# A change to a kernel

A Trainium2 kernel in raw Bass. Each change is traced through the code before it is run; then its result is given, and at the end why.

## The inputs

From the reference program:

~~~python
D_MODEL = 1024
BATCH = 1
SEQ = 512
DEPTH = 2
NSA_HEADS = 8
NSA_KV_HEADS = 2
NSA_GROUP = NSA_HEADS // NSA_KV_HEADS
HEAD_DIM = 64
ROPE_DIMS = HEAD_DIM // 4
ROPE_THETA = 500000.0
CMP_BLOCK = 32
CMP_STRIDE = 16
CMP_HIDDEN = 2 * HEAD_DIM
SLC_BLOCK = 64
SLC_TOPK = 16
WINDOW = 512
Q_BLOCK = 128
SLC_Q_CHUNK = 32
NSA_WIDTH = NSA_HEADS * HEAD_DIM
KV_WIDTH = NSA_KV_HEADS * HEAD_DIM
S5_WIDTH = 256
S5_GROUP_CH = 16
S5_GROUPS = S5_WIDTH // S5_GROUP_CH
S5_STATE = 64
N_BRANCHES = 2
N_EXPERT_GROUPS = 4
EXPERTS_PER_GROUP = 8
N_EXPERTS = N_EXPERT_GROUPS * EXPERTS_PER_GROUP
EXPERT_TOP_K = 2
EXPERT_FF = 512
MOE_BLOCK = 128
RMS_EPS = 1e-6
NEG_BIG = -1e30
IN_COLS = NSA_WIDTH + 6 * KV_WIDTH + 3 * NSA_HEADS + S5_WIDTH + N_BRANCHES * D_MODEL
kernel_name = 'hybrid_nsa_s5_hiermoe_trunk'
~~~

The reference program's inputs, by name, type and shape:

~~~text
x: float32 [1, 512, 1024]
positions: int32 [1, 512]
norm_mix: float32 [2, 1024]
norm_ffn: float32 [2, 1024]
w_in: float32 [2, 1024, 3608]
q_gain: float32 [2, 64]
k_gain: float32 [2, 64]
cmp_k_pos: float32 [2, 32, 64]
cmp_k_w1: float32 [2, 2048, 128]
cmp_k_w2: float32 [2, 128, 64]
cmp_v_pos: float32 [2, 32, 64]
cmp_v_w1: float32 [2, 2048, 128]
cmp_v_w2: float32 [2, 128, 64]
s5_a_re: float32 [2, 16, 64]
s5_a_im: float32 [2, 16, 64]
s5_log_dt: float32 [2, 16]
s5_b_re: float32 [2, 16, 64, 16]
s5_b_im: float32 [2, 16, 64, 16]
s5_c_re: float32 [2, 16, 16, 64]
s5_c_im: float32 [2, 16, 16, 64]
s5_d: float32 [2, 256]
s5_glu: float32 [2, 256, 512]
proj_nsa: float32 [2, 512, 1024]
proj_s5: float32 [2, 256, 1024]
w_out: float32 [2, 1024, 1024]
router_group: float32 [2, 1024, 4]
router_group_bias: float32 [2, 4]
router_expert: float32 [2, 1024, 32]
router_expert_bias: float32 [2, 32]
expert_gate: float32 [2, 32, 1024, 512]
expert_up: float32 [2, 32, 1024, 512]
expert_down: float32 [2, 32, 512, 1024]
~~~

## The kernel

This version passes the check below. Parts that the changes do not touch are left out, as marked.

~~~python
from contextlib import ExitStack
import itertools
import numpy as np
import concourse.bass as bass
from concourse import mybir
F32 = mybir.dt.float32
I32 = mybir.dt.int32
BF16 = mybir.dt.bfloat16
ALU = mybir.AluOpType
ACT = mybir.ActivationFunctionType
AX = mybir.AxisListType
P = 128
D = 1024
S = 512
NT = S // P
# ... lines 16 to 18 left out
KVH = 2
GRP = HEADS // KVH
DH = 64
HALF = 8
NCMP = 31
CSTR = 16
# ... lines 25 to 27 left out
S5L = 4
S5J = S // S5L
CH = 2 * SCH
NE = 32
FF = 512
# ... lines 33 to 39 left out
SCALE = DH ** -0.5
# ... lines 41 to 56 left out
FAST = 8 - PLAIN
C_FAST = 5 + PLAIN
RING_AT = [0, 1, 2] + [3, 3] + [3, 2] + [0, 2] * (FAST // 2) + [1, 0, 2]
def chunk_before(c):
    if c == C_FAST + FAST:
        return c - 2
    return max((i for i in range(c) if RING_AT[i] == RING_AT[c]), default=None)
# ... lines 64 to 75 stand in the diff
    FILL += [("z", m), ("fast", 14 + m)]
FILL += [("fast", g) for g in range(18, len(PRODUCTS) // 2)]
FIDX = {g: i for i, g in enumerate(FILL)}
def fill_cost(g):
    return 2 * KD if g[0] == "gate" else 4 if g[0] == "z" else KD
FILLED = 2 * PLAIN + 2
FILL_AHEAD = sum(fill_cost(g) for g in FILL[:FILLED])
# ... lines 83 to 109 left out
def head_cols(i):
    return slice((NCMP + 1) * i, (NCMP + 1) * (i + 1))
# ... lines 112 to 115 left out
def trunk(nc, a, out):
    with ExitStack() as ctx:
# ... lines 118 to 120 left out
        def sem(name, part="mix"):
            s = ctx.enter_context(nc.semaphore(name))
            if part:
                sems[part].append(s)
            return s
        x = sb("x", [P, NT, D])
        h = sb("h", [P, NT, D])
        hT = sb("hT", [P, KD, S])
# ... lines 129 to 134 left out
        def view(at_kb, *shape):
            n = int(np.prod(shape))
            v = arena[:, int(at_kb * KB):int(at_kb * KB) + n]
            names = "abcd"[:len(shape)]
            if len(shape) == 1:
                return v
            return v.rearrange(f"p ({' '.join(names)}) -> p {' '.join(names)}", **dict(zip(names, shape)))
# ... lines 142 to 160 left out
        hid = view(104.25, FF)
# ... lines 162 to 165 left out
        share_b = spare_slot[:, NT * P:2 * NT * P].rearrange("p (t c) -> p t c", t=NT)
        diag = spare_slot[:, 3 * NT * P:3 * NT * P + 2 * P].rearrange("p (k c) -> p k c", k=2)
        shareT = spare_slot[:, 2 * NT * P:3 * NT * P].rearrange("p (t c) -> p t c", t=NT)
        ring = [view(8 * i, KD * CW) for i in range(NRING)]
        fast_w = [view(16 * i, KD, CW) for i in range(2)]
        fast_s = [[view(16 * i + 8 + 2 * k, KD // 2, P) for k in range(3)] for i in range(2)]
        gates = view(32, 16, S)
# ... lines 173 to 179 stand in the diff
        oT = view(100, GRP, S)
        lb = view(100, 2, NST, S5L, CH)
        qn = [view(126 + 2 * t, 512) for t in range(2)] + [view(100 + 2 * t, 512) for t in range(2)]
        s5x = view(100, 2, NST, S5J)
        s5in = view(32, 2, NST, P)
        s5out = view(40, 2, NST, S5L, CH)
        s5w = [view(48 + 4 * i, NST, S5J) for i in range(4)]
        c_rows = view(108, 2, 2, DH)
        kcraw, kcn = (view(108 + i / 2, P) for i in range(2))
        vcs = view(126, 2, P)
# ... lines 190 to 195 stand in the diff
        zval, zsig = (view(114 + 4 * i, 2, S) for i in range(2))
        gT = view(122, 2, S)
        sq = view(122, D)
        spare = spare_slot
        w_glu = spare[:, D:2 * D].rearrange("p (k n) -> p k n", k=2)
        bbt = spare[:, 2 * D:2 * D + 512].rearrange("p (i t c) -> p i t c", i=4, t=NST)
        sbm = spare[:, 2 * D + 512:2 * D + 768].rearrange("p (i t c) -> p i t c", i=2, t=NST)
        toep = spare[:, 0:D].rearrange("p (t i c) -> p t i c", t=NST, i=S5L)
# ... lines 204 to 206 left out
        fast_p = [spare[:, 2432 + S * i:2432 + S * i + S] for i in range(2)]
# ... lines 208 to 216 left out
        ident = sb("ident", [P, P])
        causal = h[:, 0, 0:P]
        before = h[:, 2, 0:P]
# ... lines 220 to 225 left out
        cmpmask = h[:, 1, 0:NT * (NCMP + 1)].rearrange("p (t c) -> p t c", t=NT)
# ... lines 227 to 229 left out
        cmpmask_h = sb("cmpmask_h", [P, NT, NCMP + 1], BF16)
# ... lines 231 to 242 left out
        q_gain = sb("q_gain", [P, DH])
        k_gain = sb("k_gain", [P, DH])
        cpos = sb("cpos", [P, 2, CSTR])
# ... lines 246 to 252 left out
        pw = sb("pw", [P, 3, NST, S5L + 1])
# ... lines 254 to 257 left out
        hb = sb("hb", [P, 2])
# ... lines 259 to 271 left out
        MAXR = S // CAP
        x_rows = nc.dram_tensor("x_rows", (S, D + NROOT), F32, kind="Internal").ap()
        y_rows = nc.dram_tensor("y_rows", (2 * S, D), F32, kind="Internal").ap()
        cnt = sb("cnt", [P, 13])
        rounds = sb("rounds", [P, 2], I32)
        bank = ctx.enter_context(nc.psum_tensor("bank", [P, 8, 512], F32))
# ... lines 278 to 295 left out
        mix_in = sem("mix_in")
# ... lines 297 to 302 left out
        pj_done = sem("pj_done")
        pj_evac = sem("pj_evac")
# ... lines 305 to 314 left out
        states_ready = sem("states_ready")
# ... lines 316 to 320 left out
        half_sum = sem("half_sum")
        w_sums = sem("w_sums")
        h_sums = sem("h_sums")
        gate_ready = sem("gate_ready")
        gsig_ready = sem("gsig_ready")
        qk_mean = sem("qk_mean")
        qk_root = sem("qk_root")
# ... lines 328 to 335 stand in the diff
        exp_done = sem("exp_done")
        p_ready = sem("p_ready")
        tr_done = sem("tr_done")
        evac_act = sem("evac_act")
        evac_dve = sem("evac_dve")
        pv_done = sem("pv_done")
        o_evac = sem("o_evac")
# ... lines 343 to 386 left out
        act_chain = sem("act_chain")
# ... lines 388 to 392 left out
        N_MIX_IN = 16 * (4 + 2 + 2 + 1)
        N_DVE_CONST = 5
        def last_use(c):
            if c < 3:
                return pj_done, GIDX[("tok", c + 2, NT - 1)] + 1
            if c < 5:
                return pj_done, GIDX[[("u", 1), ("vc", 0)][c - 3]] + 1
# ... lines 400 to 405 left out
        EARLY, LATE = slice(0, S // 2), slice(S // 2, S)
# ... lines 407 to 453 left out
        def _(pool):
# ... lines 455 to 459 left out
            step(pool.memset(ident[:, :], 0.0))
# ... lines 461 to 467 left out
            step(pool.affine_select(out=ident[:, :], in_=ident[:, :], compare_op=ALU.not_equal, fill=1.0,
                                    base=0, pattern=[[-1, P]], channel_multiplier=1))
            step(pool.affine_select(out=causal[:, :], in_=causal[:, :], compare_op=ALU.is_ge, fill=BIG,
                                    base=0, pattern=[[-1, P]], channel_multiplier=1))
            step(pool.affine_select(out=before[:, :], in_=before[:, :], compare_op=ALU.is_gt, fill=0.0,
                                    base=0, pattern=[[1, P]], channel_multiplier=-1))
            step(pool.affine_select(out=cmpmask[:, :, :], in_=cmpmask[:, :, :], compare_op=ALU.is_ge, fill=BIG,
                                    base=-(CBLK - 1), pattern=[[P, NT], [-CSTR, NCMP + 1]], channel_multiplier=1))
            step(pool.affine_select(out=some[:, :], in_=some[:, :], compare_op=ALU.is_ge, fill=0.0,
# ... lines 477 to 480 left out
            step(pool.tensor_copy(ident_h[:, :], ident[:, :]))
            step(pool.tensor_copy(causal_h[:, :], causal[:, :]))
            step(pool.tensor_copy(cmpmask_h[:, :, :], cmpmask[:, :, :]))
            step(pool.tensor_copy(before_h[:, :], before[:, :]))
            step(pool.tensor_copy(iota_f[:, :], iota_i))
            step(pool.tensor_copy(row_f[:, :, :], row_i))
            assert n[0] == N_POOL
# ... lines 488 to 499 stand in the diff
                def add(out_, x1, x2):
                    return pool.tensor_tensor(out=out_, in0=x1, in1=x2, op=ALU.add)
                def half_sums(j, n):
                    m = fast_gates(j)
                    first, second = gates[:, m, :], gates[:, m + 1, :]
                    i = product_at(j, n)
# ... lines 506 to 509 left out
                    elif n in (4, 5):
# ... lines 511 to 513 left out
                    elif n == 2:
                        r = add(first[:, EARLY], product(j, 1), p)
                    elif n == 7:
                        r = add(second[:, LATE], first[:, LATE], p)
                    elif n == 4:
                        r = add(second[:, EARLY], second[:, LATE], p)
                    elif n == 5:
# ... lines 521 to 529 left out
                def weight_sum(j, n):
# ... lines 531 to 533 left out
                        pool.wait_ge(ring_in[RING_AT[c]], ring_count(c))
                    if n in (2, 4):
                        pool.wait_ge(w_sums, 4 * j + n - 1)
                    if n == 4:
                        pool.wait_ge(w_sums, 4 * j + 2)
                    out_, x1, x2, op = {1: ("s1", "a21", "a22", ALU.add), 2: ("s2", "s1", "a11", ALU.subtract),
                                        3: ("s3", "a11", "a21", ALU.subtract), 4: ("s4", "a12", "s2", ALU.subtract)}[n]
# ... lines 541 to 546 stand in the diff
                        if n in (6, 7, 5, 3) and j + 1 < FAST:
                            weight_sum(j + 1, (6, 7, 5, 3).index(n) + 1)
                def gather(idx):
                    pool.indirect_dma_start(xrow, None, x_rows[:, :], bass.IndirectOffsetOnAxis(ap=idx, axis=0),
                                            bounds_check=S - 1, oob_is_err=False).then_inc(rows_in, 16)
                def scatter(idx):
                    pool.indirect_dma_start(y_rows[:, :], bass.IndirectOffsetOnAxis(ap=idx, axis=0), yslot, None,
                                            bounds_check=2 * S - 1, oob_is_err=False).then_inc(y_out, 16)
# ... lines 555 to 590 left out
        def _(sp):
            sp.dma_start(x[:, 0, :], a["x"][0][0:P, :]).then_inc(x_tile[0], 16)
            with sp.Fori(0, DEPTH) as l:
                def small(s, dst, src):
                    sp.dma_start(dst, src, allow_slow_non_contiguous=True).then_inc(s, 16)
                def weights(c):
# ... lines 597 to 600 left out
                    if name == "proj_nsa":
                        src = lay(name, l)[:, col:col + n].rearrange("(j g d) n -> j d g n", j=KVH, g=GRP)
                        for j in range(KVH):
                            for g in range(GRP):
                                sp.dma_start(dst[DH * j:DH * j + DH, g, :], src[j, :, g, :]).then_inc(ring_in[RING_AT[c]], 16)
# ... lines 606 to 619 left out
                for g in range(2):
                    small(s5_in, sa[DH * g:DH * g + DH, 2, :], dts[g:g + 1, :].broadcast_to([DH, NST]))
# ... lines 622 to 630 left out
                for i, c in enumerate("kv"):
                    for m in range(0, CSTR, 8):
                        small(mix_in, w1[:, i, m:m + 8, :],
                              lay(f"cmp_{c}_w1", l).rearrange("(m p) n -> p m n", p=P)[:, m:m + 8, :])
                    small(mix_in, cpos[:, i, :], lay(f"cmp_{c}_pos", l).rearrange("(m e) d -> (e d) m", e=2))
                    small(mix_in, w2[:, i, :], lay(f"cmp_{c}_w2", l))
# ... lines 637 to 642 left out
                small(mix_in, w_glu, lay("s5_glu", l).rearrange("(k p) n -> p k n", p=P))
# ... lines 644 to 711 left out
        def _(pe):
# ... lines 713 to 715 left out
            def turn(t):
                pe.wait_ge(norm["mix", "h"], t + 1)
                for q in range(2):
# ... lines 719 to 721 left out
                    for k in range(4):
                        m = pe.transpose(bank[:, 4 + i % 4, P * k:P * k + P],
                                         h[:, t, P * (4 * q + k):P * (4 * q + k) + P], ident[:, :])
                    m.then_inc(norm["mix", "tr"], 1)
            def mm(dst, pairs, tap=None):
                for i, (w, m) in enumerate(pairs):
                    r = pe.matmul(dst, w, m, start=(i == 0), stop=(i == len(pairs) - 1))
                    if tap is not None and i >= len(pairs) - 4:
                        s5_step(("s5k", tap + i - (len(pairs) - 4)))
                return r
            filled = [0, 0]
            def fast_product(j, n, k):
                if n == 1 and k == 0:
                    chunk(C_FAST + j)
                elif n == 6 and k == 0:
                    pe.wait_ge(h_sums, 2)
                    pe.wait_ge(w_sums, 4 * j + 2)
                elif n == 7 and k == 0:
                    pe.wait_ge(h_sums, 4)
                    pe.wait_ge(w_sums, 4 * j + 3)
                elif n == 3 and k == 0:
# ... lines 743 to 749 left out
            def fill(cost):
                while cost > 0 and filled[0] < len(FILL):
                    i, k = filled
                    kind, m = FILL[i]
                    if k == 0 and i:
                        pe.wait_ge(fill_evac, i)
                    if kind == "fast":
                        r = fast_product(*PRODUCTS[2 * m + k // (KD // 2)], k % (KD // 2))
                        each = 1
                    else:
                        if kind == "gate":
                            w = chunk(5 + GATES.index(m) // 2)
                            lhs, rhs, n = w[:, k, P * (m % 2):P * (m % 2) + P], hT[:, k, :], KD
                        else:
                            pe.wait_ge(gelu_done, 2)
                            lhs, rhs, n = w_glu[:, k, P * m:P * m + P], gT[:, k, :], 2
                        r = pe.matmul(bank[:, FB, :], lhs, rhs, start=(k == 0), stop=(k == n - 1))
                        each = 2
                    last = (k + 1) * each == fill_cost(FILL[i])
                    if last:
                        r.then_inc(fill_done, 1)
                    filled[:] = [i + 1, 0] if last else [i, k + 1]
                    cost -= each
            def group(g, tap=None):
                i = GIDX[g]
                if i >= NBANK:
                    pe.wait_ge(pj_evac, i - NBANK + 1)
                b = bank[:, i % NBANK, :]
                kind = g[0]
                if kind == "tok" and g[1] == 2:
                    pe.wait_ge(norm["mix", "hT"], 2 * g[2] + 2)
                if kind == "u":
                    w = chunk(3)
                    r = mm(b, [(w[:, k, P * g[1]:P * g[1] + P], hT[:, k, :]) for k in range(KD)])
                elif kind in ("kc", "vc"):
                    w = chunk(4)
                    o = P * (kind == "vc")
                    r = mm(b, [(w[:, k, o:o + P], hT[:, k, :]) for k in range(KD)], tap)
                elif kind == "tok" and g[1] == 5:
                    pe.wait_ge(last_in, 16)
                    r = mm(b[:, 0:CW + 24], [(hT[:, k, P * g[2]:P * g[2] + P], w_last[:, k, :]) for k in range(KD)])
                elif kind == "tok":
                    w = chunk(g[1] - 2)
                    r = mm(b[:, 0:CW], [(hT[:, k, P * g[2]:P * g[2] + P], w[:, k, :]) for k in range(KD)], tap)
# ... lines 794 to 823 stand in the diff
                    for k in range(GRP):
                        r = pe.transpose(b[:, P * k:P * k + P], qn[t][:, P * k:P * k + P], ident[:, :])
                elif kind == "tk":
                    t = g[1]
                    for k in range(2):
                        o = 512 + 256 * k
                        r = pe.transpose(b[:, P * k:P * k + P], raw[:, t, o:o + P], ident[:, :])
                elif kind == "tkc":
                    pe.wait_ge(kcn_ready, 1)
                    r = pe.transpose(b[:, 0:NCMP], kcn[0:NCMP, :], ident[0:NCMP, 0:NCMP])
                r.then_inc(pj_done, 1)
            def s5_step(g):
                kind = g[0]
                if kind == "s5c":
                    pe.wait_ge(c_placed, 2)
                    for i in range(2):
                        for k in range(2):
                            c = P * (2 * i + k)
                            r = pe.transpose(bank[:, S5B, c:c + P], scm[:, i, k, :], ident[:, :])
                    r.then_inc(s5_tr, 1)
                elif kind == "s5l":
                    pe.wait_ge(lb_ready, 1)
                    pe.wait_ge(s5_mat, 2)
                    for i in range(2):
                        for k in range(2):
                            for j in range(4):
                                r = pe.transpose(bank[:, S5B + 2 * i + k, P * j:P * j + P],
                                                 lb[:, i, 4 * k + j, :, :].rearrange("p a b -> p (a b)"), ident[:, :])
                            r.then_inc(s5_tr, 1)
                elif kind == "s5k":
# ... lines 854 to 862 left out
                elif kind == "s5v":
                    pe.wait_ge(s5_mat, 6)
                    pe.wait_ge(taps_ready, 10)
                    pe.wait_ge(pj_evac, GIDX[("u", 1)] + 1)
                    for i in range(2):
                        for t in range(NST):
# ... lines 869 to 872 left out
                            fill(2)
                else:
                    pe.wait_ge(states_ready, 2)
                    for k, i in [(s // S5L, s % S5L) for s in range(g[1], g[2])]:
                        cols = slice(S5J * i, S5J * i + S5J)
                        for part in range(3):
                            for j in range(4):
                                t = 4 * k + j
                                w = toep[:, t, i, :] if part == 0 else s5out[:, part - 1, t, i, :]
                                m = us5[:, t, :] if part == 0 else s5x[:, part - 1, t, :]
                                r = pe.matmul(bank[CH * j:CH * j + CH, S5B + k, cols], w, m,
# ... lines 884 to 890 stand in the diff
                nk = NCMP if br == CMPB else P * (qt + 1)
                if br == CMPB:
                    if n:
                        pe.wait_ge(exp_done, 4 * (n - 1) + 1)
                    for g in range(2):
                        pe.matmul(bank[:, 0, 64 * g:64 * g + 64], qT[:, 2 * gp + g, P * qt:P * qt + P],
                                  kcT.rearrange("p j c -> p (j c)"), start=(g == 0), stop=False)
                    pe.matmul(bank[:, 0, 0:P].rearrange("p (i c) -> p i c", i=4), ident_h[:, :],
                              cmpmask_h[:, qt, :].unsqueeze(1).broadcast_to([P, 4, NCMP + 1]), start=False, stop=True)                        .then_inc(score_done, 4)
                    return
                keys = kT[:, br - 1, 0:nk]
                for i in range(4):
                    g, j = 2 * gp + i // 2, i % 2
                    pe.wait_ge(exp_done, 4 * n if UNITS[n - 1][2] == CMPB and i == 0 else 4 * (n - 1) + i + 1)
                    rows = slice(DH * j, DH * j + DH)
# ... lines 906 to 909 left out
            def values(n):
# ... lines 911 to 914 left out
                def turn_tile(kt):
# ... lines 916 to 918 left out
                    for i in range(1 if br == CMPB else 4):
                        if kt == 0:
                            pe.wait_ge(p_ready, 4 * n + (4 if br == CMPB else i + 1))
                        r = pe.transpose(bank[:, 4 + kt % 2, P * i:P * i + P], prob[:, n % 2, i, P * kt:P * kt + P], ident[:, :])
                    r.then_inc(tr_done, 1)
                def add_tile(kt):
# ... lines 925 to 929 left out
                    else:
                        for j in range(KVH):
                            v = raw[:, kt, 640 + 256 * (br - 1) + DH * j:640 + 256 * (br - 1) + DH * j + DH]
                            r = pe.matmul(bank[DH * j:DH * j + DH, 6, 0:2 * P], v,
# ... lines 934 to 941 left out
                fill(FILL_LAST)
# ... lines 943 to 973 left out
            def turn_x(t, c):
# ... lines 975 to 977 left out
                for k in range(4):
                    r = pe.transpose(bank[:, 4 + c, P * k:P * k + P], x[:, t, 512 * c + P * k:512 * c + P * k + P], ident[:, :])
# ... lines 980 to 1007 left out
            def keep_at_work(n):
                for i in range(n):
                    pe.matmul(bank[:, 3, :], ident[:, :], x[:, i % NT, 0:512], start=True, stop=True)
# ... lines 1011 to 1043 left out
            def experts(l):
                def turn_rows():
                    for k in range(KD):
                        r = pe.transpose(bank[:, k // 4, P * (k % 4):P * (k % 4) + P],
                                         xrow[:, k:D:KD], ident[:, :])
                        if k % 4 == 3:
                            r.then_inc(xt_done, 1)
                def keep_turning(n):
                    for i in range(n):
                        pe.matmul(bank[:, i % 2, 0:CW], ident[:, :], w_r.rearrange("p k n -> p (k n)")[:, 0:CW], start=True, stop=True)
# ... lines 1054 to 1062 left out
                def pair(pp, base, last):
# ... lines 1064 to 1079 left out
                    if last:
                        pe.wait_ge(shares_ready, 1)
                        for t in range(NT):
                            r = pe.transpose(bank[:, 7, P * t:P * t + P], share[:, t, :], ident[:, :])
# ... lines 1084 to 1089 left out
                    for f in range(KF):
                        r = pe.transpose(bank[:, 6, P * f:P * f + P], hid[:, f:FF:KF], ident[:, :])
# ... lines 1092 to 1133 left out
            for i in range(4):
                pe.matmul(bank[:, 3, :], ident[:, :], bbw.rearrange("p i t c -> p (i t c)"), start=True, stop=True)
# ... lines 1136 to 1138 left out
            for l in range(DEPTH):
# ... lines 1140 to 1143 left out
                group(("tok", 2, 0))
                turn(1)
                group(("tok", 3, 0))
                pe.wait_ge(x_tile[NT - 1], 16 * (l + 1))
                group(("tok", 4, 0))
                turn(2)
                group(("tok", 5, 0))
                turn(3)
                for c in range(2, 6):
                    group(("tok", c, 1))
                pe.wait_ge(norm["mix", "hT"], 2 * NT)
                group(("u", 0))
                group(("u", 1))
                s5_step(("s5c", 0))
                for c in range(2, 6):
                    group(("tok", c, 2))
                group(("kc", 0))
                s5_step(("s5l", 0))
                group(("vc", 0), tap=0)
                group(("tok", 2, 3), tap=4)
                for c in range(3, 6):
                    group(("tok", c, 3))
                s5_step(("s5v", 0))
                for t in range(NT):
                    group(("tq", t))
                    group(("tk", t))
# ... lines 1170 to 1178 stand in the diff
                pe.wait_ge(pj_evac, len(GROUPS))
                pe.wait_ge(gelu_done, 1)
                scores(0)
                for n in range(len(UNITS)):
                    fill(FILL_AT[n])
                    if n + 1 < len(UNITS):
                        scores(n + 1)
                    values(n)
                fill(2 * KD * len(FILL))
# ... lines 1188 to 1196 left out
        def _(act):
# ... lines 1198 to 1210 left out
            def ffn_norm(t):
                ffn_square(t, 0)
                for c in range(2 if t < NT - 1 else 1):
# ... lines 1214 to 1216 left out
                    act.activation(xT[:, t % 2, 4 * c:4 * c + 4, :].rearrange("p k t -> p (k t)"), bank[:, 4 + c, :], ACT.Copy)\
# ... lines 1218 to 1225 left out
            def evac(g):
                i = GIDX[g]
                act.wait_ge(pj_done, i + 1)
                b = bank[:, i % NBANK, :]
                kind = g[0]
                if kind == "u":
                    for j in range(4):
                        for i in range(S5L):
                            r = act.activation(us5[CH * (S5L - 1 - i):CH * (S5L - i), 4 * g[1] + j, :],
                                               b[CH * j:CH * j + CH, i:S:S5L], ACT.Copy)
                elif kind in ("kc", "vc"):
                    o = 1 if kind == "vc" else 0
                    for hh in range(KVH):
                        rows = slice(DH * hh, DH * hh + DH)
                        for e in range(2):
                            r = act.activation(k2[DH * e:DH * e + DH, o, hh, :], b[rows, e:S:2], ACT.Copy)
                elif kind == "tok":
                    if g[1] == 5:
# ... lines 1244 to 1253 stand in the diff
                    else:
                        act.wait_ge(kv_zero, 2)
                        for i in range(4):
                            o = DH * (i % 2)
                            r = act.activation(vcs[head_cols(i), i // 2, o:o + DH][0:NCMP], b[head_cols(i), 0:DH][0:NCMP], ACT.Copy)
                elif kind == "tq":
                    r = act.activation(qT[:, :, P * g[1]:P * g[1] + P], b.rearrange("p (g t) -> p g t", g=GRP), ACT.Copy,
                                       scale=-SCALE)
                elif kind == "tk":
                    r = act.activation(kT[:, :, P * g[1]:P * g[1] + P],
                                       b[:, 0:2 * P].rearrange("p (g t) -> p g t", g=2), ACT.Copy)
                elif kind == "tkc":
                    for hh in range(KVH):
                        rows = slice(DH * hh, DH * hh + DH)
                        r = act.activation(kcT[rows, hh, 0:NCMP], b[rows, 0:NCMP], ACT.Copy)
                r.then_inc(pj_evac, 1)
# ... lines 1270 to 1273 left out
            def evac_fill(i):
                kind, m = FILL[i]
                act.wait_ge(fill_done, i + 1)
                if kind == "fast":
                    if m >= 2:
                        act.wait_ge(half_sum, sums_through(m - 1))
                    r = act.activation(fast_p[m % 2], bank[:, FB, :], ACT.Copy)
                elif kind == "gate":
                    r = act.activation(gates[:, m, :], bank[:, FB, :], ACT.Tanh, scale=0.5)
                elif m < 2:
                    r = act.activation(zval[:, m, :], bank[:, FB, :], ACT.Copy, scale=0.5)
                else:
                    r = act.activation(zsig[:, m - 2, :], bank[:, FB, :], ACT.Tanh, scale=0.5)
                r.then_inc(fill_evac, 1)
# ... lines 1288 to 1292 left out
            def evac_fills(step):
                for i in fills_ending(step):
                    evac_fill(i)
                for j in tanh_at(step):
                    tanh_fast(j)
            def table_of(function, n):
                act.activation(hb[:, 0:1], some[:, :], function).then_inc(act_chain, 1)
                act.wait_ge(act_chain, n)
            def gelus(k):
                act.wait_ge(y_done, k + 1)
                act.activation(gT[:, k, :].rearrange("p (c i) -> p i c", i=S5L),
                               bank[:, S5B + k, :].rearrange("p (i c) -> p i c", i=S5L), ACT.Gelu_apprx_tanh)\
                   .then_inc(gelu_done, 1)
            def exp(n, i):
# ... lines 1307 to 1310 left out
                if br == CMPB:
                    p, s = prob[:, n % 2, 0, head_cols(i)], bank[:, 0, head_cols(i)]
                else:
                    p, s = (y[:, i, 0:P * (qt + 1)] for y in (prob[:, n % 2], bank))
                act.activation(p, s, ACT.Exp, scale=-1.0,
                               bias=nbias[:, n % 2, i:i + 1], accum_out=rsum[:, n % 2, i:i + 1])\
                   .then_inc(exp_done, 1)
            def evac_prob(n, kt):
# ... lines 1319 to 1323 left out
                act.activation(pT[:, c % 4, 0:w], bank[:, 4, 0:w], ACT.Copy).then_inc(evac_act, 1)
            def evac_heads(n):
                qt, gp, br = UNITS[n]
                act.wait_ge(pv_done, first_tr(n + 1))
                act.activation(oT[:, 2 * gp:2 * gp + 2, P * qt:P * qt + P],
                               bank[:, 6, 0:2 * P].rearrange("p (g t) -> p g t", g=2), ACT.Copy)\
# ... lines 1330 to 1336 left out
            act.dma_start(pos_i[0:NCMP, NT:NT + 1],
                          a["positions"][0, CBLK - 1:S].rearrange("(c o) -> c o", o=1)[0:(NCMP - 1) * CSTR + 1:CSTR, :],
                          allow_slow_non_contiguous=True).then_inc(x_in, 16)
            for l in range(DEPTH):
                enter(act, mix_clear, l)
                act.activation(hb[:, 0:1], some[:, :], ACT.Sqrt)
                for t in range(NT):
                    if t == NT - 1:
                        for g in TOKS[0][:2]:
                            evac(g)
# ... lines 1347 to 1350 left out
                for g in TOKS[0][2:]:
                    evac(g)
# ... lines 1353 to 1363 left out
                for g in TOKS[1] + [("u", 0)]:
                    evac(g)
                qk_roots(0)
                evac(("u", 1))
                qk_roots(1)
                for g in TOKS[2] + [("kc", 0), ("vc", 0)] + TOKS[3]:
                    evac(g)
                qk_roots(2)
                evac_fill(0)
                qk_roots(3)
                act.wait_ge(ng_copied, NT)
                act.activation(gsig.rearrange("p t n -> p (t n)"), gsig.rearrange("p t n -> p (t n)"), ACT.Tanh, scale=0.5)\
                   .then_inc(gsig_ready, 1)
                evac_fill(1)
                for t in range(NT):
                    evac(("tq", t))
                    evac(("tk", t))
# ... lines 1381 to 1391 stand in the diff
                evac(("tkc", 0))
                evac_fill(5)
                gelus(1)
                for i in range(4):
                    exp(0, i)
                for n in range(len(UNITS)):
                    evac_fills(2 * n)
                    evac_prob(n, 0)
                    evac_fills(2 * n + 1)
                    for i in range(4):
                        if n + 1 < len(UNITS):
# ... lines 1403 to 1421 left out
                with act.Fori(0, nb * PAIRS) as it:
                    wait_reg(act, gate_free, it * 2 + 2)
                    act.activation(hid, bank[:, 2, :], ACT.Silu, scale=slot_root).then_inc(silu_done, 1)
                    wait_reg(act, at_done, it + 1)
                    act.activation(actT.rearrange("p a b -> p (a b)"), bank[:, 6, :], ACT.Copy).then_inc(at_ready, 1)
                    wait_reg(act, half_done, it + 1)
                    wait_reg(act, yslot_free, it + 1)
                    act.activation(yslot[:, 0:512], bank[:, 4, :], ACT.Copy).then_inc(y_ready, 1)
                    wait_reg(act, down_free, it + 1)
                    act.activation(yslot[:, 512:1024], bank[:, 5, :], ACT.Copy).then_inc(y_ready, 1)
                leave(act, left_exp)
        @block.vector
        def _(dve):
            TT, TS, STT = dve.tensor_tensor, dve.tensor_scalar, dve.scalar_tensor_tensor
# ... lines 1436 to 1441 left out
            def reduce_angle(link, src, k, sin_in, cos_in, last):
                link.do(TS(k, src, 1.0 / TWO_PI, ROUND, ALU.mult, ALU.add))
                link.do(TS(k, k, ROUND, None, ALU.subtract))
                link.do(STT(sin_in, k, -PI_1, src, ALU.mult, ALU.add))
                link.do(STT(sin_in, k, -PI_2, sin_in, ALU.mult, ALU.add))
                link.do(STT(sin_in, k, -PI_3, sin_in, ALU.mult, ALU.add))
# ... lines 1448 to 1491 left out
            for l in range(DEPTH):
# ... lines 1493 to 1503 left out
                for g in range(2):
                    TS(scm[:, :, :, DH * g:DH * g + DH], c_rows, of_half[:, g:g + 1], None, ALU.mult).then_inc(c_placed, 1)
# ... lines 1506 to 1529 left out
                for i, op in ((0, ALU.subtract), (1, ALU.add)):
                    for g in range(2):
                        rows = slice(DH * g, DH * g + DH)
# ... lines 1533 to 1557 left out
                wide = [w.rearrange("p t j -> p (t j)").rearrange("p (t i c) -> p t i c", t=NST, i=S5L) for w in s5w]
                cut3 = [w[:, :, 0:S5L - 1, :] for w in wide]
                link(dve.tensor_copy(lb[:, :, :, 0, :], bbw[:, :, :, :]))
                r, r2 = complex_product(lb[:, 0, :, 1:S5L, :], lb[:, 1, :, 1:S5L, :],
                                        spread(bbw[:, 0], S5L - 1), spread(bbw[:, 1], S5L - 1),
                                        bc(pr[:, :, 1:S5L], CH), bc(pi[:, :, 1:S5L], CH), cut3)
# ... lines 1564 to 1566 left out
                def sums_qk(t):
                    if t < NT:
                        rows, cols, width, src = slice(0, P), slice(16 * t, 16 * t + 16), D, raw[:, t, :]
                        dve.wait_ge(pj_evac, GIDX[("tok", 5, t)] + 1)
                    else:
                        rows, cols, width, src = slice(0, NCMP), slice(64, 66), P, kcraw[0:NCMP, :]
                        dve.wait_ge(pj_evac, GIDX[("cmp", 0)] + 1)
                    do(TT(sq[rows, 0:width], src, src, ALU.mult))
                    do(dve.tensor_reduce(qstat[rows, 0, cols], sq[rows, 0:width].rearrange("p (n d) -> p n d", d=DH),
                                         AX.X, ALU.add))
                    TS(qstat[:, 1, cols], qstat[:, 0, cols], 1.0 / DH, EPS, ALU.mult, ALU.add).then_inc(qk_mean, 1)
# ... lines 1578 to 1600 left out
                def norm_qk(t):
                    r = qstat[:, 0, 16 * t:16 * t + 16]
                    Q = qn[t].rearrange("p (g d) -> p g d", d=DH)
                    K = raw[:, t, 512:1024].rearrange("p (b g d) -> p b g d", b=2, d=DH)[:, :, 0:2, :]
                    rk = r[:, 8:16].rearrange("p (b g) -> p b g", b=2)[:, :, 0:2].unsqueeze(3).broadcast_to([P, 2, 2, DH])
                    for j in range(KVH):
                        link(TT(Q.rearrange("p (g j) d -> p g j d", j=KVH)[:, :, j, :],
                                raw[:, t, 256 * j:256 * j + 256].rearrange("p (g d) -> p g d", d=DH),
                                bc(r[:, GRP * j:GRP * j + GRP], DH), ALU.mult))
                    do(TT(K, K, rk, ALU.mult))
                    link(TT(Q, Q, mid(q_gain[:, :], 8), ALU.mult))
                    do(TT(K, K, k_gain[:, :].unsqueeze(1).unsqueeze(1).broadcast_to([P, 2, 2, DH]), ALU.mult))
# ... lines 1613 to 1625 left out
                c_re, c_im = (spread(cT[:, i].rearrange("p k (j c) -> p (k j) c", c=CH), S5L) for i in range(2))
# ... lines 1627 to 1631 left out
                link(TT(dmat[0:CH], ident[0:CH, 0:CH].unsqueeze(1).broadcast_to([CH, NST, CH]), bc(sd[0:CH, :], CH), ALU.mult))
# ... lines 1633 to 1649 left out
                def place_taps():
                    dve.wait_ge(taps_done, 1)
                    for i in range(S5L):
                        for b in range(i, S5L):
                            d = b - i
                            dst = toep[CH * (S5L - 1 - i):CH * (S5L - i), :, b, :]
# ... lines 1656 to 1658 left out
                def double(k, src):
                    link(TT(v(T1), ts(src), ts(src), ALU.mult))
                    do(STT(ts(k), tc(src), 2.0, ts(src), ALU.mult, ALU.mult))
# ... lines 1662 to 1678 left out
                def chunk_scan():
# ... lines 1680 to 1700 left out
                    TT(s5x[:, 0, :, 1:S5J], s5w[0][:, :, 0:n], s5w[2][:, :, 0:n], ALU.subtract).then_inc(states_ready, 1)
                    dve.wait_ge(states_ready, 1)
                    link(TT(w[0], w[3], rc, ALU.mult))
                    do(TT(w[2], w[1], rs_, ALU.mult))
                    TT(s5x[:, 1, :, 1:S5J], s5w[0][:, :, 0:n], s5w[2][:, :, 0:n], ALU.add).then_inc(states_ready, 1)
                def token_sums(*which):
                    b = fast_tokens()
                    for n in which:
                        if n == 3:
                            dve.wait_ge(fill_done, 2 * PLAIN)
                        if n in (2, 4):
                            dve.wait_ge(h_sums, n // 2)
                        out_, x1, x2 = {1: ("t1", "b12", "b11"), 2: ("t2", "b22", "t1"), 4: ("t4", "b21", "t2"),
                                        3: ("t3", "b22", "b12")}[n]
                        x1, x2 = b[x1], b[x2]
# ... lines 1716 to 1721 stand in the diff
                token_sums(4, 3)
                sums_qk(NT)
                K3 = kcn[0:NCMP, :].rearrange("p (g d) -> p g d", d=DH)
                do(TT(K3, kcraw[0:NCMP, :].rearrange("p (g d) -> p g d", d=DH), bc(qstat[0:NCMP, 0, 64:66], DH), ALU.mult))
                do(TT(K3, K3, mid(k_gain[0:NCMP, :], 2), ALU.mult))
                rope([(K3, 0)], slice(0, NCMP), NT)
                dve.sem_inc(kcn_ready, 1)
                dve.wait_ge(gsig_ready, 1)
                do(TS(gsig, gsig, 1.0, 0.5, ALU.add, ALU.mult))
                def gate_s5():
                    dve.wait_ge(fill_evac, FIDX[("z", 3)] + 1)
                    for m in range(2):
                        STT(sT[:, m, :], zsig[:, m, :], 1.0, zval[:, m, :], ALU.add, ALU.mult).then_inc(sT_ready, 1)
# ... lines 1735 to 1747 left out
                def weigh(n):
# ... lines 1749 to 1753 left out
                    gv = gsig[:, qt, :].rearrange("p (j g b) -> p g j b", j=KVH, g=GRP)[:, 2 * gp:2 * gp + 2, :, br]
# ... lines 1755 to 1757 left out
                    if br == CMPB:
                        pr = prob[:, n % 2, 0, 0:P].rearrange("p (i c) -> p i c", i=4)
                        TT(pr, pr, bc(s, NCMP + 1), ALU.mult).then_inc(p_ready, 4)
# ... lines 1761 to 1781 left out
                for m in range(KD):
# ... lines 1783 to 1786 left out
                    link(STT(gates[:, m, :], gates[:, m, :], 1.0, bank[:, o, :], ALU.add, ALU.mult))
                    do(STT(gates[:, 8 + m, :], gates[:, 8 + m, :], 1.0, bank[:, o + 1, :], ALU.add, ALU.mult))
# ... lines 1789 to 1791 left out
                def mix_in_x(t, c):
                    dve.wait_ge(out_mm, 2 * t + c + 1)
                    xv = x[:, t, 512 * c:512 * c + 512]
                    STT(xv, bank[:, c, :], 0.5, xv, ALU.mult, ALU.add).then_inc(x_mixed, 1)
# ... lines 1796 to 1802 left out
                def choose(t):
# ... lines 1804 to 1806 left out
                    do(STT(L, bank[:, 6 + t % 2, 0:NR], row_root[:, t, 0:1], b_r[:, :], ALU.mult, ALU.add))
                    def first_max(src, n, top, first):
                        do(dve.tensor_reduce(top, src, AX.X, ALU.max))
                        do(STT(rt[:, 4, 0:n], src, top, desc[:, 0:n], ALU.is_equal, ALU.mult))
# ... lines 1811 to 1813 left out
                    do(STT(g4(rt[:, 1, :]), bc(rt[:, 0, 0:4], 8), BIG, g4(L[:, 4:NR]), ALU.mult, ALU.add))
                    tops, first = rt[:, 6, 0:8], [place[:, FIRST, t, k:k + 1] for k in range(2)]
                    do(dve.max(tops, rt[:, 1, :]))
                    for k in range(2):
                        n = link(STT(rt[:, 4 + k, :], rt[:, 1, :], tops[:, k:k + 1], desc[:, :], ALU.is_equal, ALU.mult))
# ... lines 1819 to 1821 left out
                    n = link(STT(rt[:, 5, :], desc[:, :], first[0], rt[:, 5, :], ALU.not_equal, ALU.mult))
# ... lines 1823 to 1827 left out
                def assign(t):
# ... lines 1829 to 1840 left out
                    n = link(STT(pl(T0_), pl(PAIR), 2.0, pl(FIRST), ALU.mult, ALU.add))
# ... lines 1842 to 1851 left out
                    link(STT(pl(B_), pl(ROUND_), -float(CAP), pl(H64), ALU.mult, ALU.add))
                    do(STT(pl(A_), pl(ROUND_), float(PAIRS), pl(PAIR), ALU.mult, ALU.add))
# ... lines 1854 to 1901 left out
                do(STT(w_near[:, :, :], place[:, A_, :, :], cnt[:, 12:13], wk, ALU.is_equal, ALU.mult))
# ... lines 1903 to 1916 left out
                def gated(it):
                    wait_reg(dve, silu_done, it + 1)
                    wait_reg(dve, up_free, it * 2 + 2)
                    STT(hid, bank[:, 3, :], slot_root, hid, ALU.mult, ALU.mult).then_inc(act_ready, 1)
# ... lines 1921 to 1940 left out
                def add_far(t, *ks):
                    for k in ks or range(2):
# ... lines 1943 to 1946 left out
                        STT(x[:, t, :], ytok[t][:, k, :], w_far[:, t, k:k + 1], x[:, t, :], ALU.mult, ALU.add)\
# ... lines 1948 to 1975 left out
                else:
                    for k in range(2):
                        TS(diag[:, k, :], ident[:, :], w_far[:, NT - 1, k:k + 1], None, ALU.mult).then_inc(diag_ready, 1)
# ... lines 1979 to 1989 left out
def kernel(**inputs):
# ... lines 1991 to 1996 left out
    for name in _INS:
# ... lines 1998 to 2001 left out
        aps[name] = nc.dram_tensor(f"in_{name}", v.shape, _mybir.dt.from_np(v.dtype), kind="ExternalInput").ap()
    out = nc.dram_tensor("out_0", (1, 512, 1024), _mybir.dt.float32, kind="ExternalOutput").ap()
# ... lines 2004 to 2006 left out
~~~

## The check

Each version is built for the chip and then run in the instruction-level simulator with its race detector on. The run must end, and the outputs must be finite and agree with the reference within bounds. A version can fail by a data race, a semaphore race, a deadlock, NaN or inf, wrong values, a read of memory that it has not written, or a refusal by the build. The simulator fills memory that was never written with NaN and refuses most reads of bytes that still belong to an earlier tile.

## Change 1, to the kernel above

~~~diff
--- before.py
+++ after.py
@@ -64,12 +64,12 @@
 TOKS = [[("tok", c, t) for c in range(2, 6)] for t in range(NT)]
 GROUPS = TOKS[0] + TOKS[1] + [("u", 0), ("u", 1)] + TOKS[2] + [("kc", 0), ("vc", 0)] + TOKS[3]
 GROUPS += [x for t in range(NT) for x in (("tq", t), ("tk", t))]
-GROUPS += [("hid", 0), ("hid", 1), ("cmp", 0), ("cmp", 1), ("tkc", 0)]
+GROUPS += [("hid", 0), ("th", 0), ("cmp", 0), ("cmp", 1), ("tkc", 0)]
 GIDX = {g: i for i, g in enumerate(GROUPS)}
 NBANK = 3
 S5B = 3
 FB = 7
-ORDER = (1, 6, 2, 7, 4, 5, 3)
+ORDER = (1, 2, 6, 7, 4, 5, 3)
 PRODUCTS = [(j, n) for j in range(FAST) for n in ORDER]
 FILL = [("gate", i) for i in GATES[:2 * PLAIN]] + [("fast", g) for g in range(14)]
 for m in range(4):
@@ -173,7 +173,7 @@
         qT = view(64, GRP, S)
         kT = view(72, 2, S)
         w_last = view(64, KD, CW + 24)
-        k2 = view(76, 2, KVH + 1, S // 2)
+        k2 = view(76, 2, KVH, S // 2)
         w1 = view(82, 2, 16, P)
         prob = view(76, 2, GRP, S)
         pT = view(92, 4, S)
@@ -190,6 +190,9 @@
         kcT = view(127, KVH, NCMP + 1)
         gcmp = view(109.5, 2, 64)
         w2 = view(98, 2, DH)
+        ghid = view(98.5, P)
+        hid_pos = view(99, 2, P)
+        ones = view(80, DH)
         us5 = view(110, NST, S5J)
         sT = view(110, 2, S)
         rot_c, rot_s = (view(114 + 4 * i, NST, S5J) for i in range(2))
@@ -328,8 +331,8 @@
         qk_ready = sem("qk_ready")
         kcn_ready = sem("kcn_ready")
         ng_copied = sem("ng_copied")
-        cpos_zero = sem("cpos_zero")
         cpos_ready = sem("cpos_ready")
+        ones_ready = sem("ones_ready")
         kv_zero = sem("kv_zero")
         score_done = sem("score_done")
         max_ready = sem("max_ready")
@@ -488,12 +491,7 @@
             pool.sem_inc(mix_clear, 1)
             pool.sem_inc(exp_clear, 1)
             with pool.Fori(0, DEPTH) as l:
-                for i in range(2):
-                    pool.memset(k2[:, i, KVH, :], 0.0).then_inc(cpos_zero, 1)
-                pool.wait_ge(cpos_zero, 2)
-                pool.wait_ge(mix_in, N_MIX_IN)
-                for i in range(2):
-                    pool.tensor_copy(k2[:, i, KVH, 0:CSTR], cpos[:, i, :]).then_inc(cpos_ready, 1)
+                pool.memset(ones, 1.0).then_inc(ones_ready, 1)
                 pool.wait_ge(pj_done, GIDX[("tk", NT - 1)] + 1)
                 for y in (vcs, kcT):
                     pool.memset(y, 0.0).then_inc(kv_zero, 1)
@@ -541,6 +539,7 @@
                     pool.tensor_tensor(out=w[out_], in0=w[x1], in1=w[x2], op=op).then_inc(w_sums, 1)
                 for n in range(1, 5):
                     weight_sum(0, n)
+                pool.wait_ge(states_ready, 2)
                 for g in range(len(PRODUCTS) // 2):
                     group_sums(g)
                     for j, n in PRODUCTS[2 * g:2 * g + 2]:
@@ -794,30 +793,35 @@
                 elif kind == "hid":
                     pe.wait_ge(mix_in, N_MIX_IN)
                     pe.wait_ge(pj_evac, i)
-                    pe.wait_ge(cpos_ready, 2)
-                    n = KVH + 1
+                    pe.wait_ge(ones_ready, 1)
+                    pe.wait_ge(cpos_ready, 2 * CSTR)
+                    for c in range(2):
+                        pe.matmul(b[DH * c:DH * c + DH, 0:P], ones, hid_pos[:, c, :], start=True, stop=False)
+                    n = KVH * (NCMP + 1) - 1
+                    windows = k2.rearrange("p c h t -> p c (h t)")
                     for m in range(CSTR):
                         for c in range(2):
-                            r = pe.matmul(bank[:, (i + c) % NBANK, 0:n * NCMP].rearrange("p (h c) -> p h c", h=n),
-                                          w1[:, c, m, :], k2[:, c, :, m:m + CSTR // 2 * (NCMP - 1) + 1:CSTR // 2],
-                                          start=(m == 0), stop=(m == CSTR - 1))
-                            if m == CSTR - 1 and c == 0:
-                                r.then_inc(pj_done, 1)
-                        if m % 4 < 3:
-                            fill(2)
-                    r.then_inc(pj_done, 1)
+                            r = pe.matmul(b[DH * c:DH * c + n, 0:P],
+                                          windows[:, c, m:m + CSTR // 2 * (n - 1) + 1:CSTR // 2], w1[:, c, m, :],
+                                          start=False, stop=(m == CSTR - 1))
+                        if m == CSTR - 1:
+                            r.then_inc(pj_done, 1)
+                        fill(2)
                     return
+                elif kind == "th":
+                    pe.wait_ge(pj_evac, GIDX[("hid", 0)] + 1)
+                    r = pe.transpose(b[:, 0:P], ghid[:, :], ident[:, :])
                 elif kind == "cmp":
-                    pe.wait_ge(pj_evac, GIDX[("hid", g[1])] + 1)
+                    pe.wait_ge(pj_evac, GIDX[("th", 0)] + 1)
                     if g[1] == 0:
                         for hh in range(KVH):
                             r = mm(b[0:NCMP, DH * hh:DH * hh + DH],
-                                   [(gcmp[:, 0, NCMP * hh:NCMP * hh + NCMP], w2[:, 0, :])])
+                                   [(gcmp[:, 0, head_cols(hh)][:, 0:NCMP], w2[:, 0, :])])
                     else:
                         for i in range(4):
                             hh = i % 2
                             r = mm(b[head_cols(i), 0:DH][0:NCMP],
-                                   [(gcmp[:, 1, NCMP * hh:NCMP * hh + NCMP], w2[:, 1, :])])
+                                   [(gcmp[:, 1, head_cols(hh)][:, 0:NCMP], w2[:, 1, :])])
                 elif kind == "tq":
                     t = g[1]
                     pe.wait_ge(qk_ready, t + 1)
@@ -884,7 +888,7 @@
                                               start=(part == 0), stop=(part == 2))
                             if i == S5L - 1 and part == 2:
                                 r.then_inc(y_done, 1)
-                            if part == 0:
+                            if part == 0 and k == 0:
                                 fill(2)
             def scores(n):
                 qt, gp, br = UNITS[n]
@@ -1170,9 +1174,11 @@
                     fill(2)
                 group(("hid", 0))
                 s5_step(("s5y", 0, 1))
+                group(("th", 0))
+                s5_step(("s5y", 1, 2))
                 group(("cmp", 0))
                 group(("cmp", 1))
-                s5_step(("s5y", 1, S5L))
+                s5_step(("s5y", 2, S5L))
                 group(("tkc", 0))
                 s5_step(("s5y", S5L, 2 * S5L))
                 assert filled == [FILLED, 0]
@@ -1244,10 +1250,9 @@
                         act.activation(gsig[:, g[2], :], b[:, CW:CW + 24], ACT.Copy).then_inc(ng_copied, 1)
                     r = act.activation(raw[:, g[2], CW * (g[1] - 2):CW * (g[1] - 1)], b[:, 0:CW], ACT.Copy)
                 elif kind == "hid":
-                    act.activation(hb[:, g[1]:g[1] + 1], b[:, KVH * NCMP:KVH * NCMP + 1], ACT.Copy).then_inc(act_chain, 1)
-                    act.wait_ge(act_chain, g[1] + 1)
-                    r = act.activation(gcmp[:, g[1], 0:2 * NCMP], b[:, 0:2 * NCMP], ACT.Gelu_apprx_tanh,
-                                       bias=hb[:, g[1]:g[1] + 1])
+                    r = act.activation(ghid[:, :], b[:, 0:P], ACT.Gelu_apprx_tanh)
+                elif kind == "th":
+                    r = act.activation(gcmp.rearrange("p c n -> p (c n)"), b[:, 0:P], ACT.Copy)
                 elif kind == "cmp":
                     if g[1] == 0:
                         r = act.activation(kcraw[0:NCMP, :], b[0:NCMP, 0:P], ACT.Copy)
@@ -1381,11 +1386,11 @@
                 for i in range(2, 4):
                     evac_fill(i)
                 evac(("hid", 0))
-                evac(("hid", 1))
+                evac(("th", 0))
                 evac(("cmp", 0))
                 evac(("cmp", 1))
                 qk_roots(NT)
-                table_of(ACT.Gelu_apprx_tanh, 3)
+                table_of(ACT.Gelu_apprx_tanh, 1)
                 act.wait_ge(states_ready, 2)
                 evac_fill(4)
                 gelus(0)
@@ -1716,6 +1721,16 @@
                         if n == 4:
                             x1, x2 = (y.rearrange("p k (b d) -> p k b d", b=2) for y in (x1, x2))
                         TT(b[out_], x1, x2, ALU.subtract).then_inc(h_sums, 1)
+                dve.wait_ge(mix_in, N_MIX_IN)
+                for m in range(CSTR):
+                    for i in range(2):
+                        w, c = w1[:, i, m, :], cpos[:, i, m:m + 1]
+                        if m:
+                            dve.wait_ge(cpos_ready, 2 * (m - 1) + i + 1)
+                            r = STT(hid_pos[:, i, :], w, c, hid_pos[:, i, :], ALU.mult, ALU.add)
+                        else:
+                            r = TS(hid_pos[:, i, :], w, c, None, ALU.mult)
+                        r.then_inc(cpos_ready, 1)
                 dve.wait_ge(pj_done, GIDX[("tk", NT - 1)] + 1)
                 chunk_scan()
                 token_sums(1, 2)
~~~

### Trace

1. Inventory, in diff order.
   - GROUPS: `("hid", 1)` becomes `("th", 0)`, so the length is unchanged. ORDER swaps products 2 and 6.
   - k2 shrinks from 3 to 2 slots per tensor. New arena views: ghid (98.5), hid_pos (99), ones (80).
   - Semaphore cpos_zero goes and ones_ready comes.
   - Pool: the memsets and copies into k2 become one memset of ones. `pool.wait_ge(states_ready, 2)` is added before the group sums.
   - PE "hid": a bias matmul by ones, then 63-row outputs at partitions 64c of one bank, with `fill(2)` on every m. A transpose "th" is new, and "cmp" indexes by head_cols.
   - PE s5y: fills only for `k == 0`. The calls become (0,1), th, (1,2), cmp, cmp, (2,4), tkc, (4,8).
   - Act: Gelu into ghid, then a copy into gcmp. The table_of count falls from 3 to 1.
   - DVE: 32 ops build hid_pos, counted by cpos_ready.

2. Space. k2 is 2*2*256 = 1024 floats, 4 KB, at 76..80. ones is 64 floats at 80..80.25, and w1 starts at 82. w2 fills 98..98.5, ghid (128 floats) 98.5..99, hid_pos (256 floats) 99..100. prob (76..92) and pT (92..100) overlap these, but they are written during the units, behind PE work that follows these reads. No printed view collides while live.

3. Windows. n = 2*32 - 1 = 63 and the step is 8. At m=0 the columns are 0, 8, .., 496; at m=15 they are 15..511, the last of the 512. Rows 0..30 are head 0, row 31 straddles the heads, rows 32..62 are head 1. `head_cols(hh)[0:NCMP]` picks 0..30 and 32..62, so the indexing is right. Row 31 is finite, because Act writes all of k2.

4. Could the two bias matmuls clear each other's bits in the shared bank? Each has start=True. The Trainium skill's PSUM page says that first_mm clears the bank only on the 32-partition quadrants written. c=0 writes quadrants 0 and 1, c=1 writes 2 and 3, so the groups are disjoint. Rows 63 and 127 keep the bias alone and are written. The Gelu read of `b[:, 0:P]` therefore finds only written data.

5. hid_pos. At m=0, TS writes both halves and the count reaches 2. At m=1, i=0 the wait is for 1, which is op (0,0). At m=15, i=1 it is for 2*14+2 = 30, which is op (14,1). PE waits for 2*16 = 32, the full number. w1 and cpos are covered by the N_MIX_IN wait. ones is covered by ones_ready.

6. Removed waits: PE's cpos_ready 2 and Pool's cpos_zero and mix_in went with the k2 bias slot. Act's `act_chain` incs for hid went too, so the only one left before table_of is its own, matching the argument 1.

7. Fill budget. RING_AT has the seven entries [0,1,2],[3,3],[3,2] before the fast pattern, so C_FAST = 5 + PLAIN = 7, PLAIN = 2 and FILLED = 6. FILL is gates 0..3 (cost 16 each, cumulative 64), then fast 0 (64..72) and fast 1 (72..80). FILL_AHEAD is 80.
   - Old spend from "hid" on: 12 calls of 2 = 24 in hid and 8 calls = 16 in s5y, 40 together. The assert held, so hid starts at 40, inside gate 2.
   - New spend: 16 calls = 32 in hid and 4 calls (k=0, i=0..3) = 8 in s5y, again 40. `assert filled == [FILLED, 0]` holds.

8. The split has moved, though. Hid now runs from 40 to 72. Gate 2 ends after m=3. Gate 3 opens at m=4 with a wait for fill_evac 3 and ends after m=11. Fast 0 opens at m=12 with a wait for fill_evac 4 and ends at m=15. Act issues `evac_fill(2)` and `evac_fill(3)` before `evac(("hid", 0))`, so these two waits can be met. Fast 0 holds products (0,1) and (0,2). Its printed gate is chunk 7, in ring slot 0 behind chunk 0, and product 2 falls under neither printed sum wait, for 6 or for 7. Hid can finish.

9. Next on PE is `s5_step(("s5y", 0, 1))`. After states_ready it does k=0, i=0, part 0, then `fill(2)`. filled is now [5, 0], so `if k == 0 and i: pe.wait_ge(fill_evac, i)` demands fill_evac >= 5. That needs evacuations 0..4, including `evac_fill(4)`.
   Where is it on Act? The order is `evac_fill(2)`, `evac_fill(3)`, `evac(("hid", 0))`, `evac(("th", 0))`, `evac(("cmp", 0))`, `evac(("cmp", 1))`, `qk_roots(NT)`, `table_of`, `act.wait_ge(states_ready, 2)`, `evac_fill(4)`. The evacuation of "th" begins with `act.wait_ge(pj_done, i + 1)`, and that increment comes from `group(("th", 0))`, which PE issues only after s5y(0,1).

10. Does anything break the circle? PE is held at fill_evac >= 5 while only 4 have been counted. Act, a strict FIFO, is held at pj_done for th. Only evac_fill increments fill_evac, and only PE groups increment pj_done. PE's wait sits in its own instruction stream ahead of the transpose, and the only reordering the skill gives PE is LDWEIGHTS pulled ahead of matmuls, so th cannot pass it. In the old order s5y(0,1) was still filling fast 0 (64..66), needing fill_evac 4. Fast 1 opened in s5y(4,8), after the hid, cmp and tkc groups had all been issued. That is how the old order avoided the circle.

11. Remaining places.
   - ORDER: product 2 carries no sum wait, and 6 still waits for h_sums 2 and w_sums 2. The waits inside half_sums and `sums_through` are left out, so the 2/6 swap cannot be fully closed there.
   - Pool's new states_ready wait is fed by DVE's chunk_scan, which the printed lines do not tie to Pool's later sums.
   - Neither place is reached before step 9.

12. Weighing: the new arithmetic and memory uses hold up where printed. Step 9 is a circular wait in the first layer, on every schedule, with PE waiting for fill evacuation 5 and Act waiting for the "th" transpose queued behind that wait. The forecast is a deadlock.

Verdict before the run: it deadlocks (chance of passing: 4 in 100).

### Result

The version deadlocked.

~~~text
DeadlockException: Deadlock detected!
simulate(): machine quiescent with 21 timeline(s) still parked — deadlock:
  core 0 I-102: parked on SemWait { wait: SyncWait { sync_type: semaphore, id: 154, ant_name: Some("fill_evac"), wait_mode: sem_ge_imm, wait_value: Some(5), wait_reg: None }, receive_overhead_ns: 35 }
  core 0 I-10484: parked on SemWait { wait: SyncWait { sync_type: semaphore, id: 138, ant_name: Some("pj_evac"), wait_mode: sem_ge_imm, wait_value: Some(31), wait_reg: None }, receive_overhead_ns: 7 }
  core 0 I-12900: parked on SemWait { wait: SyncWait { sync_type: semaphore, id: 153, ant_name: Some("fill_done"), wait_mode: sem_ge_imm, wait_value: Some(8), wait_reg: None }, receive_overhead_ns: 0 }
[cut]
~~~

## Trying a fix

Steps 9 and 10 found it: I-102 is parked on `fill_evac` 5, the count that PE's wait in s5y(0,1) needs too. I-10484's `pj_evac` 31 matches DVE's `sums_qk(NT)`, as `("cmp", 0)` has index 30. The list is cut. Act must run `evac_fill(4)`, behind its states wait, before "th".

~~~diff
--- before.py
+++ after.py
@@ -1387,4 +1387,6 @@
                     evac_fill(i)
                 evac(("hid", 0))
+                act.wait_ge(states_ready, 2)
+                evac_fill(4)
                 evac(("th", 0))
                 evac(("cmp", 0))
@@ -1392,6 +1394,4 @@
                 qk_roots(NT)
                 table_of(ACT.Gelu_apprx_tanh, 1)
-                act.wait_ge(states_ready, 2)
-                evac_fill(4)
                 gelus(0)
                 evac(("tkc", 0))
~~~

Fast 0 ends in hid, so `fill_done` 5 is reachable before "th"; `states_ready` comes from DVE without Act's later work, since DVE was already parked at `sums_qk(NT)`. The fill total stays 80, and fast 1 ends in s5y(2,4), before Act's `evac_fill(5)`. The risk is that Pool's first sums, or the write to `fast_p[0]`, now come earlier against left-out buffer users, and that the 2/6 swap misses a sum wait. A pass is more likely than not. Chance of passing: 73 in 100.

The patched version passed the check.

The run confirms that `evac_fill(4)` behind the states wait and ahead of "th" removes the circle; it was not run on a chip. It cures the fault and adds no order in front of "th", because PE's s5y(0,1) already waits for `states_ready` 2 and, in its fill, for `fill_evac` 5 before PE issues that transpose. All of the change stays. That the parked DVE wait was `sums_qk(NT)` remains a match by count.

## Why change 1 failed

The rule comes from the code: `if k == 0 and i: pe.wait_ge(fill_evac, i)` holds PE's whole stream until Act has evacuated every earlier fill. Before the change, fill 5 opened in the last s5y call, behind every group that Act evacuates ahead of `evac_fill(4)`. The circle lies in the program's own waits, so a chip would hang too; the Trainium skill's page on debugging hangs lists unsatisfiable semaphore waits as a cause.

The trace in hindsight. The forecast was right. Steps 9 and 10 decided it, resting on the recount in steps 7 and 8, and these four hold.

Recounted: 64 + 16 = 80 for six fills. The old spend was 24 + 16 and the new one is 32 + 8, both from 40. Gate 2 ends at m=3, gate 3 at m=11 and fast 0 at m=15, which leaves `[5, 0]`. The window range 15 + 8*62 = 511 and the `cpos_ready` counts 30 and 32 also hold.

One sentence is false: step 11 ends "Neither place is reached before step 9." By step 8 the swapped product (0, 2) runs inside "hid", and the s5y step of step 9 waits for `states_ready` 2, the end of `chunk_scan`, before its fill. Neither place takes part in the circle, so the forecast does not rest on that sentence.

Step 11 left the swap of products 2 and 6 and Pool's `states_ready` wait open on left-out lines. The patched version keeps both and passes in the simulator, which settles nothing about a chip.

To carry over. When filler work is moved to earlier steps of one engine's stream, recount at which step each filler item now opens, and check that the other engine's evacuation which that opening waits for is not queued behind a result the first engine issues later.
